# A change to a kernel

A Trainium2 kernel in Tile. Each change is traced through the code before it is run; then its result is given, and at the end why.

## The inputs

From the reference program:

~~~python
D_MODEL = 1024
BATCH = 1
SEQ = 256
DEPTH = 1
HEAD_DIM = 64
SB_HEADS = 8
MB_HEADS = 8
SB_WIDTH = SB_HEADS * HEAD_DIM
MB_WIDTH = MB_HEADS * HEAD_DIM
SB_QBLOCK = 128
MB_BLOCK = 256
MB_TOPK = 3
MB_QCHUNK = 64
REL_BUCKETS = 32
REL_MAX_DIST = 128
IN_WIDTH = 3 * SB_WIDTH + 3 * MB_WIDTH + 2 * D_MODEL
N_EXPERTS = 64
N_GROUPS = 8
TOPK_GROUPS = 4
TOPK_EXPERTS = 8
EXPERT_FF = 256
SHARED_FF = 256
ROUTED_SCALE = 2.5
MOE_ROW_BLOCK = 256
N_MOD = 6
EPS = 1e-6
NEG = -1e30
D_CONV = D_MODEL
CONV_WIDTH = 3
MLA_HEADS = 8
QK_NOPE = 128
QK_ROPE = 64
V_HEAD = 128
Q_LORA = 256
KV_LORA = 128
ROPE_THETA = 10000.0
Q_BLOCK = 128
MEM_LEN = 256
MEM_HEADS = 4
MEM_HEAD_DIM = D_MODEL // MEM_HEADS
N_EXPERTS_2 = 16
EXPERT_FF_2 = 1024
CAPACITY_FACTOR = 2
IN_COLS = 3 * D_CONV + Q_LORA + KV_LORA + QK_ROPE + 2 * D_MODEL
_drawn_inputs = setup_inputs
def setup_inputs(seed=0):
    out = dict(first_inputs(seed))
    for name, value in second_inputs(seed + 1).items():
        if name != "x":
            out[name + "_2"] = value
    return out
def setup_inputs(seed=0):
    import zlib
    import numpy as np
    out = dict(_drawn_inputs(seed))
    spreads = {}
    factors = {'norm_mix_g_2': 2.917,
     'conv_b_2': 4.249,
     'q_norm_g_2': 8.0,
     'kv_norm_g_2': 8.0,
     'b_gate_2': 8.0,
     'norm_mem_g_2': 8.0,
     'norm_memkv_g_2': 8.0,
     'norm_moe_g_2': 10.209,
     'norm_final_g_2': 8.031}
    for name, (base, spread) in spreads.items():
        noise = np.random.default_rng([zlib.crc32(name.encode()), seed]).standard_normal(out[name].shape)
        drawn = base * np.exp(spread * noise) if base else spread * noise
        out[name] = __import__('jax').numpy.asarray(drawn.astype(out[name].dtype))
    for name, factor in factors.items():
        out[name] = (out[name] * factor).astype(out[name].dtype)
    return out
~~~

## The kernel

This version passes the check below. Parts that the changes do not touch are left out, as marked.

~~~python
import math
from collections import deque
from contextlib import ExitStack, nullcontext
import numpy as np
import concourse.bass as bass
import concourse.tile as tile
from concourse import mybir
from concourse.masks import make_identity
F32 = mybir.dt.float32
F32R = mybir.dt.float32r
BF16 = mybir.dt.bfloat16
I32 = mybir.dt.int32
# ... lines 13 to 17 left out
P = 128
T = 256
D = 1024
KD = D // P
# ... lines 22 to 27 left out
def _group_pairs():
# ... lines 29 to 32 left out
    while s or p or q:
        g = []
        for lst in (p, p) if len(out) < 4 or (len(p) > 2 and len(out) % 2) or not q else (q, s if s else p):
            if lst:
                g.append(lst.pop(0))
        if g:
            out.append(g)
# ... lines 40 to 43 left out
    if TAP is not None and name in TAP:
        nc.sync.dma_start(TAP[name], ap)
def body(tc, I, out):
    nc = tc.nc
    ctx = ExitStack()
    const = ctx.enter_context(tc.tile_pool(name="const", bufs=1))
# ... lines 50 to 54 left out
    def bank(tag="d"):
        return banks["pool"].tile([P, 512], F32, name="ps_" + tag, tag=tag, bufs=banks["bufs"][tag])
    def big(slot, shape, dt, name):
        return const.tile(shape, dt, name=name, tag=f"m{slot}")
# ... lines 59 to 70 left out
    def add_lanes(*ids):
        lanes.extend(ids)
    def drop_lanes(*ids):
        for i in ids:
            lanes.remove(i)
    def load(src):
        w = ring_tile()
        w = w[:, :src.shape[-1]]
        nc.sync.dma_start(w, src)
        return w
# ... lines 81 to 84 left out
    vec = cload("vec", list(I["vec"].shape), eng=nc.sync)
# ... lines 86 to 103 left out
    before = const.tile([P, T], BF16, name="before")
    nc.gpsimd.memset(before, 1.0)
    nc.gpsimd.affine_select(out=before, in_=before, pattern=[[1, T]], base=0, channel_multiplier=-1,
                            compare_op=ALU.is_gt, fill=0.0)
    after = const.tile([64, 64], F32, name="after")
    nc.gpsimd.memset(after, 1.0)
    nc.gpsimd.affine_select(out=after, in_=after, pattern=[[-1, 64]], base=0, channel_multiplier=1,
                            compare_op=ALU.is_gt, fill=0.0)
# ... lines 112 to 122 left out
        ps = bank("t")
# ... lines 124 to 126 left out
    def rsqrt_of(pool, ms, width, after=None):
# ... lines 128 to 146 left out
        ps = bank(tag)
# ... lines 148 to 151 left out
    def order(late, early):
        tc.add_manual_dep(late.ins, early.ins.name,
# ... lines 154 to 192 left out
    class Split:
        def __init__(self, *slots):
            self.slots = deque(slots)
        def chunk(self, w, nk, ncols, eng=nc.vector):
            hs, ls = [], []
            n2 = max(nk // 2, 1)
            for u in range(nk // n2):
# ... lines 200 to 203 left out
                hs.append(hi.rearrange("p (k n) -> p k n", k=n2))
                ls.append(lo.rearrange("p (k n) -> p k n", k=n2))
            return (lambda k, a, b: hs[k // n2][:, k % n2, a:b]), (lambda k, a, b: ls[k // n2][:, k % n2, a:b])
        def feat(self, src, ah, al, ncols, nk, evac, loaded=None, eng=nc.vector):
            hv, lv = self.chunk(load(src) if loaded is None else loaded, nk, ncols, eng)
# ... lines 209 to 216 left out
        def tok(self, src, ah, al, ncols, nk, evac, loaded=None, eng=nc.vector):
            hv, lv = self.chunk(load(src) if loaded is None else loaded, nk, ncols, eng)
# ... lines 219 to 231 left out
    add_lanes(17, 18, 19, 20, 5, 6, 10, 12, 13)
# ... lines 233 to 237 left out
    def ada(ps, u, first, last, pair):
        for half in range(2):
            w = load(I["w_ada"][2 * pair + half]).rearrange("p (k n) -> p k n", k=4)
            for j in range(4):
                mm = nc.tensor.matmul(ps[32 * j:32 * j + 32], scz[:, 4 * half + j, 31 - u:63 - u], w[:, j],
                                 start=(first and half == 0), stop=(last and half == 1),
                                 tile_position=(0, 32 * j))
        return mm
# ... lines 246 to 257 left out
    wk = [load(I["w_mem_kv"][0])]
# ... lines 259 to 277 left out
    nc.gpsimd.affine_select(out=flip, in_=flip, pattern=[[1, P]], base=1 - P, channel_multiplier=1,
                            compare_op=ALU.is_equal, fill=0.0)
# ... lines 280 to 296 left out
    for i in range(4):
        mm = ada(ps_a, i, i == 0, i == 3, i)
        if i < 3:
            wk.append(load(I["w_mem_kv"][i + 1]))
# ... lines 301 to 306 left out
    for i in range(4):
        ps = bank("t")
        f = nc.tensor.matmul(ps, flip, relU[:, 2 * i:2 * i + 2].rearrange("p a n -> p (a n)"), start=True, stop=True)
        order(f, mm)
# ... lines 311 to 318 left out
    drop_lanes(5, 6, 10, 12, 13)
# ... lines 320 to 326 left out
    for nm, slot in (("sb", 3), ("mb", 4)):
# ... lines 328 to 348 left out
    pairs = iter(range(8))
    def more_ada():
        u = next(pairs, None)
# ... lines 352 to 365 left out
    nc.gpsimd.affine_select(out=ntri, in_=ntri, pattern=[[-1, P]], base=0, channel_multiplier=1,
                            compare_op=ALU.is_ge, fill=0.0)
# ... lines 368 to 375 left out
    def scores(lhs, rhs, n, i0, l0, nl, r0, nr, stop=True):
        pss = [bank("s").rearrange("p (h q) -> p h q", q=nr) for _ in range(2)]
        for i in range(n):
            for r in range(2):
                q = slice(64 * r, 64 * r + 64)
                nc.tensor.matmul(pss[r][:, i], lhs[q, i0 + i, l0:l0 + nl], rhs[q, i0 + i, r0:r0 + nr],
                                 start=(i == 0), stop=(stop and i == n - 1))
        return pss
    def softplus(ps, nq, name):
# ... lines 385 to 391 left out
        nc.gpsimd.affine_select(out=sp, in_=sp, pattern=[[0, 512 // nq], [1, nq]], base=0, channel_multiplier=-1,
                                compare_op=ALU.is_gt, fill=0.0)
        return sp
    def stick(ps, nq):
        a = (keep() if nq == P else aTs()).rearrange("p (h q) -> p h q", q=nq)
        nc.scalar.activation(a, ps, AF.Exp)
        nc.gpsimd.affine_select(out=a, in_=a, pattern=[[0, 512 // nq], [1, nq]], base=0, channel_multiplier=-1,
                                compare_op=ALU.is_gt, fill=0.0)
        return a
    def av(nm, v, j, a0, a1):
        ps = bank("t").rearrange("p (a t) -> p a t", a=2)
# ... lines 403 to 429 left out
    def mb_p(n, i0, qb):
        nk = P * (qb + 1)
        pss = scores(qk["q_mb"], qk["k_mb"], n, i0, qb * P, P, 0, nk)
        ps_ = []
        for r in range(2):
            s = pa.tile([P, n, nk], F32, name="mb_s", tag="t512", bufs=3)
            nc.vector.tensor_add(s, pss[r], bias[:, 2 * i0 + r:2 * (i0 + n - 1) + r + 1:2, T - nk:])
# ... lines 437 to 446 left out
            ps_.append(p)
# ... lines 448 to 450 left out
    for j in range(2):
        p1 = mb_p(2, 2 * j, 1)
        a0 = []
        for r in range(2):
# ... lines 455 to 460 left out
            a0.append(a)
        ps = bank("t").rearrange("p (h q) -> p h q", h=4)
# ... lines 463 to 468 left out
    add_lanes(10, 12, 13)
# ... lines 470 to 479 left out
    ps = bank("t")
# ... lines 481 to 494 left out
    for c in range(2):
        gts = []
        for u in range(2):
            gts.append(gmb().rearrange("p (a t) -> p a t", a=2))
# ... lines 499 to 507 left out
        ps = bank("t")
# ... lines 509 to 531 left out
    drop_lanes(10, 12, 13)
# ... lines 533 to 540 left out
    ps = bank("t").rearrange("p (b e) -> p b e", b=2)
# ... lines 542 to 553 left out
    for b in range(2):
        for q in range(2):
# ... lines 556 to 558 left out
            raws.append(ps)
# ... lines 560 to 601 left out
    nc.vector.tensor_tensor(sel, mr, mc, op=ALU.not_equal)
    selb = pm.tile([P, 2, 64], BF16, name="selb")
    nc.vector.tensor_copy(selb, sel)
    cc = pm.tile([64, 1], F32, name="cc")
    ps = bank("t").rearrange("p (u e) -> p u e", u=2)
    for b in range(2):
        nc.tensor.matmul(ps[:64, 0, :64], onesb[:, :64], selb[:, b], start=(b == 0), stop=(b == 1))
    for b in range(2):
        count_pe = nc.tensor.matmul(ps[:64, 1, :1], selb[:, b], onesb[:, :1], start=(b == 0), stop=(b == 1))
    nc.vector.tensor_copy(cc, ps[:64, 1, :1])
    crow = pm.tile([64, 64], F32, name="crow")
    nc.vector.tensor_copy(crow, ps[:64, 0, :64])
    gtr = pm.tile([64, 64], F32, name="gtr")
    nc.vector.tensor_scalar(gtr, crow, cc, 0.0, op0=ALU.is_gt, op1=ALU.add)
    same = pm.tile([64, 64], F32, name="same")
    nc.vector.tensor_scalar(same, crow, cc, 0.0, op0=ALU.is_equal, op1=ALU.add)
    nc.vector.tensor_mul(same, same, after)
    nc.vector.tensor_add(gtr, gtr, same)
    pos = pm.tile([64, 1], F32, name="pos")
    nc.vector.reduce_sum(pos, gtr, axis=AX)
    perm = pm.tile([64, 64], F32, name="perm")
    nc.vector.tensor_scalar(perm, iota[:64, :64], pos, 0.0, op0=ALU.is_equal, op1=ALU.add)
    permb = pm.tile([64, 64], BF16, name="permb")
    nc.vector.tensor_copy(permb, perm)
    ec = pm.tile([64, 2, 32], F32, name="ec")
    nc.vector.tensor_copy(ec[:, 0], iotac[:64].to_broadcast([64, 32]))
    nc.vector.tensor_copy(ec[:, 1], cc.to_broadcast([64, 32]))
    ps = bank("t").rearrange("p (u n) -> p u n", u=2)
    for u in range(2):
        idx_pe = nc.tensor.matmul(ps[:32, u, :64], ec[:, u], perm, start=True, stop=True)
    idx = pm.tile([1, 64], I32, name="idx")
    idx_dve = nc.vector.tensor_copy(idx, ps[:1, 0, :64])
    cso = pm.tile([1, 64], F32, name="cso")
    nc.vector.tensor_copy(cso, ps[:1, 1, :64])
    wt = pm.tile([P, 2, 64], F32, name="wt")
    nc.vector.tensor_mul(wt, score, sel)
    ws = pm.tile([P, 2], F32, name="ws")
    nc.vector.reduce_sum(ws, wt, axis=AX)
    nc.vector.reciprocal(ws, ws)
    for b in range(2):
        nc.vector.tensor_scalar(wt[:, b], wt[:, b], ws[:, b:b + 1], 2.5, op0=ALU.mult, op1=ALU.mult)
    ps = bank("t")
    nc.tensor.matmul(ps[:64, :T], selb[:, 0], before, start=True, stop=False)
    nc.tensor.matmul(ps[:64, P:T], selb[:, 1], before[:, :P], start=False, stop=True)
    ps2 = bank("t").rearrange("p (u t) -> p u t", u=2)
    for b in range(2):
        nc.tensor.transpose(ps2[:64, 0, b * P:(b + 1) * P], sel[:, b], ident)
        rank_pe = nc.tensor.transpose(ps2[:64, 1, b * P:(b + 1) * P], wt[:, b], ident)
    sw = pm.tile([64, 2, T], F32, name="sw")
    nc.vector.tensor_copy(sw, ps2[:64])
    selT, wT = sw[:, 0], sw[:, 1]
    rkT = pm.tile([64, T], F32, name="rkT")
    nc.vector.scalar_tensor_tensor(rkT, ps[:64, :T], 1.0, selT, op0=ALU.add, op1=ALU.mult)
    nc.vector.tensor_scalar(rkT, rkT, 1.0, 0.0, op0=ALU.subtract, op1=ALU.add)
    rkTb = pm.tile([64, T], BF16, name="rkTb")
    nc.vector.tensor_copy(rkTb, rkT)
    over = pm.tile([1, 64], F32, name="over")
    nc.vector.tensor_tensor(over, cso, caprow, op=ALU.is_gt)
    flag = pm.tile([1, 1], F32, name="flag")
    nc.vector.reduce_max(flag, over, axis=AX)
    flagi = pm.tile([1, 1], I32, name="flagi")
    nc.vector.tensor_copy(flagi, flag)
    ps = bank("t").rearrange("p (u b n) -> p u b n", u=2, b=2)
    for b in range(2):
        nc.tensor.matmul(ps[:, 0, b, :64], rkT[:, b * P:(b + 1) * P], perm, start=True, stop=True)
        nc.tensor.matmul(ps[:, 1, b, :64], wT[:, b * P:(b + 1) * P], perm, start=True, stop=True)
    rkS = pm.tile([P, 2, 64], F32, name="rkS")
    nc.vector.tensor_copy(rkS, ps[:, 0, :, :64])
    wS = pm.tile([P, 2, 64, 2], F32R, name="wS")
    nc.scalar.copy(wS[:, :, :, 0], ps[:, 1, :, :64])
    nc.vector.tensor_sub(wS[:, :, :, 1], ps[:, 1, :, :64], wS.bitcast(F32)[:, :, :, 0])
    capc = pm.tile([64, 1], F32, name="capc")
    lt = pm.tile([64, 2], F32, name="lt")
    nc.vector.tensor_scalar(lt[:, 0:1], pos, float(N1), float(CAP1 - CAP2), op0=ALU.is_lt, op1=ALU.mult)
    nc.vector.tensor_scalar(lt[:, 1:2], pos, float(N1 + N2), float(CAP2 - CAP4), op0=ALU.is_lt, op1=ALU.mult)
    nc.vector.tensor_add(capc, lt[:, 0:1], lt[:, 1:2])
    nc.vector.tensor_scalar(capc, capc, float(CAP4), 0.0, op0=ALU.add, op1=ALU.add)
    wov = pm.tile([64, T], F32, name="wov")
    nc.vector.scalar_tensor_tensor(wov, rkT, capc, wT, op0=ALU.is_ge, op1=ALU.mult)
    wov_d = dram.tile([64, T], F32, name="wov_d")
# ... lines 682 to 693 stand in the diff
        t = pe.tile([P, T], F32, name="sgt", tag="act")
        nc.vector.tensor_mul(t, ps[:, :T], r2row)
        if u == 0:
            nc.scalar.activation(sgl[:, a], t, AF.Silu, bias=b)
# ... lines 698 to 706 stand in the diff
        mem_v = big(5, [P, 2, D], F32, "mem_v")
        for c in range(4):
            w = wv[c].rearrange("p (k n) -> p k n", k=KD)
            for b in range(2):
                ps = bank("d")
# ... lines 712 to 717 stand in the diff
        w = load(I["w_down_sh"]).rearrange("p (f n) -> p f n", f=2)
        for j in range(4):
            ps = bank("d").rearrange("p (a t) -> p a t", a=2)
            for a in range(2):
# ... lines 722 to 727 stand in the diff
    def eload(tensor, reg, half):
        w = ring_tile()
        src = tensor[bass.ds(reg, 1)] if half is None else tensor[bass.ds(reg, 1), half]
        issued.append(nc.sync.dma_start(w, src.rearrange("e p n -> p (e n)")).ins)
# ... lines 732 to 737 stand in the diff
            cap = P // n
            for b in range(2):
                g_dve[:] = [nc.vector.tensor_tensor(
                    G[:, b, g].rearrange("p (e s) -> p e s", e=n),
                    iota[:, None, :cap].to_broadcast([P, n, cap]),
                    rkS[:, b, i0:i0 + n, None].to_broadcast([P, n, cap]), op=ALU.is_equal)]
        return G
    def expert_pair(groups, G):
        xg = big(xgs[0], [P, KD, 2 * P], F32, "xg")
        xgs.rotate(1)
        for q in range(KD // 2):
            ps = bank("g").rearrange("p (a s) -> p a s", a=2)
            for a in range(2):
                k = 2 * q + a
                for b in range(2):
                    m = G[:, b].rearrange("p g s -> p (g s)")
                    nc.tensor.matmul(ps[:, a], ht_hi[:, b, k * P:(k + 1) * P], m, start=(b == 0), stop=False)
# ... lines 755 to 764 stand in the diff
        regs, first = [], []
        for j in range(n):
            with tc.issue_after(issued[-8]) if len(issued) >= 8 else nullcontext():
                regs.append(nc.sync.value_load(idx[0:1, i0 + j:i0 + j + 1], min_val=0, max_val=63))
            first.append(eload(I["w_gu"], regs[j], 0))
        ps = bank("t")
        for j in range(n):
            c = permb[:, i0 + j:i0 + j + 1]
            nc.tensor.matmul(ps[cap * j:cap * (j + 1), :T],
                             bass.AP(tensor=c.tensor, offset=c.offset, ap=[c.ap[0], [0, cap]]), rkTb,
                             start=True, stop=True, **tp(j))
        S = pe.tile([P, T], F32R, name="S", tag="S")
        nc.vector.tensor_scalar(S, ps[:, :T], slotc(n), 0.0, op0=ALU.is_equal, op1=ALU.add)
        ps = bank("t")
        for b in range(2):
            nc.tensor.matmul(ps[:, :2 * n], G[:, b], wS[:, b, i0:i0 + n].rearrange("p e u -> p (e u)"),
                             start=(b == 0), stop=(b == 1))
        wsl = pe.tile([P, 1], F32, name="wsl", tag="wsl")
        if n > 1:
            wm = pe.tile([P, 2 * n], F32, name="wm", tag="wm")
            nc.vector.tensor_mul(wm, ps[:, :2 * n], own(n))
            nc.vector.reduce_sum(wsl, wm, axis=AX)
        else:
            nc.vector.reduce_sum(wsl, ps[:, :2], axis=AX)
        pg = bank("u")
        for half in range(2):
            ws = [w.rearrange("p (k n) -> p k n", k=4)
                  for w in (first if half == 0 else [eload(I["w_gu"], r, 1) for r in regs])]
            for k in range(4):
                for j in range(n):
# ... lines 795 to 802 stand in the diff
        nc.vector.scalar_tensor_tensor(act, pg[:, 256:], wsl, sl, op0=ALU.mult, op1=ALU.mult)
        pt = bank("t")
        for f in range(2):
            nc.tensor.transpose(pt[:, f * P:(f + 1) * P], act[:, f * P:(f + 1) * P], ident)
        aT = pe.tile([P, 2, P], F32, name="aT2", tag="aT2")
        nc.scalar.copy(aT.rearrange("p f s -> p (f s)"), pt[:, :256])
        wd = [eload(I["w_down_e"], r, None).rearrange("p (f n) -> p f n", f=2) for r in regs]
        yy = big(yys[0], [P, 2, D], F32R, "yy")
        yys.rotate(1)
        yh, yl = yy[:, 0], yy[:, 1]
        for h in range(2):
            py = bank("y")
            for f in range(2):
                for j in range(n):
                    nc.tensor.matmul(py[cap * j:cap * (j + 1)], aT[:, f, cap * j:cap * (j + 1)],
                                     wd[j][:, f, h * 512:(h + 1) * 512], start=(f == 0), stop=(f == 1), **tp(j))
            split(py, yh[:, h * 512:(h + 1) * 512], yl[:, h * 512:(h + 1) * 512])
        for q in range(KD // 2):
            ps = bank("c").rearrange("p (a t) -> p a t", a=2)
            for a in range(2):
                k = 2 * q + a
                nc.tensor.matmul(ps[:, a], yh[:, k * P:(k + 1) * P], S, start=True, stop=False)
                nc.tensor.matmul(ps[:, a], yl[:, k * P:(k + 1) * P], S, start=False, stop=True)
            if i0 == GROUP_PAIRS[0][0][0]:
# ... lines 827 to 860 stand in the diff
        for k in range(KD):
            nc.vector.scalar_tensor_tensor(h2[:, k], xT[:, k], A2[:, k:k + 1], r2row, op0=ALU.mult, op1=ALU.mult)
            nc.scalar.activation(h2[:, k], h2[:, k], AF.Identity, bias=B2[:, k:k + 1])
        with tc.For_i(0, 64, 1) as e:
            wc = pe.tile([P, 2], F32, name="wc", tag="wsl2")
            nc.sync.dma_start(wc, wov_d[bass.ds(e, 1)].rearrange("e (b p) -> p (e b)", p=P))
            ws = [eload(I["w_gu"], e, half).rearrange("p (k n) -> p k n", k=4) for half in range(2)]
            wd = eload(I["w_down_e"], e, None).rearrange("p (f n) -> p f n", f=2)
            aT = pe.tile([P, 2, T], F32, name="aTf", tag="yy")
            for b in range(2):
                pg = bank("u")
                for k in range(KD):
                    nc.tensor.matmul(pg, h2[:, k, b * P:(b + 1) * P], ws[k // 4][:, k % 4],
                                     start=(k == 0), stop=(k == KD - 1))
                sl = pe.tile([P, 256], F32, name="slf", tag="sl")
                nc.scalar.activation(sl, pg[:, :256], AF.Silu)
                act = pe.tile([P, 256], F32, name="actf", tag="act")
                nc.vector.scalar_tensor_tensor(act, pg[:, 256:], wc[:, b:b + 1], sl, op0=ALU.mult, op1=ALU.mult)
                pt = bank("t").rearrange("p (f s) -> p f s", f=2)
                for f in range(2):
                    nc.tensor.transpose(pt[:, f, :P], act[:, f * P:(f + 1) * P], ident)
                nc.vector.tensor_copy(aT[:, :, b * P:(b + 1) * P], pt[:, :, :P])
            for q in range(KD // 2):
                ps = bank("c").rearrange("p (a t) -> p a t", a=2)
                for a in range(2):
                    k = 2 * q + a
                    for f in range(2):
                        nc.tensor.matmul(ps[:, a], wd[:, f, k * P:(k + 1) * P], aT[:, f], start=(f == 0),
                                         stop=(f == 1))
                nc.vector.tensor_add(y1[:, 2 * q:2 * q + 2], ps, y1[:, 2 * q:2 * q + 2])
    del issued[:]
    for gp in GROUP_PAIRS[FB:]:
        expert_pair(gp, slots(gp))
    tap(nc, "y1", y1)
    b2.close()
    b3 = ExitStack()
    open_banks(b3, "b3", d=2, s=3, t=3)
    drop_lanes(2, 10, 11, 12, 13, 20)
    SP = Split(3, 4, 14)
    pb = b3.enter_context(tc.tile_pool(name="pb", bufs=1))
    cos2 = pb.tile([P, T], F32, name="cos2")
    nc.gpsimd.dma_start(cos2, I["cos"])
    sin2 = pb.tile([P, T], F32, name="sin2")
    nc.gpsimd.dma_start(sin2, I["sin"])
    fg = col("final_g", KD)
    fgm = pb.tile([P, KD], F32, name="fgm")
    nc.vector.tensor_mul(fgm, fg, col("norm_mix_g", KD))
    h_hi = big(8, [P, KD, T], F32R, "h_hi")
    h_lo = big(9, [P, KD, T], F32R, "h_lo")
    def scaled_split(k, g):
        nc.scalar.activation(h_hi[:, k], xT[:, k], AF.Copy, scale=g[:, k:k + 1])
        nc.vector.scalar_tensor_tensor(h_lo[:, k], xT[:, k], g[:, k:k + 1], h_hi.bitcast(F32)[:, k],
                                       op0=ALU.mult, op1=ALU.subtract)
    for k in range(KD):
        nc.vector.scalar_tensor_tensor(xT[:, k], y1[:, k], mod[:, 5, k:k + 1], xT[:, k], op0=ALU.mult, op1=ALU.add)
        scaled_split(k, fgm)
    acc, acc2 = [pb.tile([P, T], F32, name="acc", tag="acc", bufs=2) for _ in range(2)]
    squares(pb, acc, xT, range(KD))
    last = squares(pb, acc2, xT, range(KD), scale=fg, eng=nc.vector)
    r1 = rsqrt_of(pb, token_sums(acc), D, last)
    m2 = pb.tile([P, 2], F32, name="m2")
    nc.vector.tensor_mul(m2, r1, r1)
    nc.vector.tensor_mul(m2, m2, token_sums(acc2))
    r12 = rsqrt_of(pb, m2, D)
    nc.vector.tensor_mul(r12, r12, r1)
    r12r = rows(pb.tile([P, T], F32, name="r12r"), r12)
    rb = r12r[:, None, :].to_broadcast([P, 2, T])
    def rope(dst, ps, n, cs, sn):
        sw = t512().rearrange("p (a t) -> p a t", a=2)[:, :n]
        for q in range(4):
            o = 32 * (q ^ 1)
            (nc.scalar.copy if q % 2 else nc.vector.tensor_copy)(sw[32 * q:32 * q + 32], ps[o:o + 32])
        nc.vector.tensor_mul(dst, ps, cs[:, None, :].to_broadcast([P, n, T]))
        nc.gpsimd.tensor_mul(sw, sw, sn[:, None, :].to_broadcast([P, n, T]))
        nc.gpsimd.tensor_add(dst, dst, sw)
    t512 = quarters(7, "t512")
    tsm = quarters(2, "tsm")
    cq = tsm().rearrange("p (a t) -> p a t", a=2)
    SP.feat(I["w_in2"][12], h_hi, h_lo, 256, KD, lambda j, ps: nc.vector.tensor_mul(cq, ps, rb))
    ckv = pb.tile([P, 1, T], F32, name="ckv")
# ... lines 941 to 953 left out
    def conv():
        for c in range(4):
# ... lines 956 to 977 left out
            yield
            SP.feat(I["w_in2"][8 + c], h_hi, h_lo, 256, KD, ev_v)
            yield
            SP.feat(I["w_in2"][4 + c], h_hi, h_lo, 256, KD, ev_gb)
            yield
    cv = conv()
    for _ in range(2):
        next(cv)
# ... lines 986 to 995 left out
    next(cv)
# ... lines 997 to 1003 left out
    wk = load(I["w_ukv"])
# ... lines 1005 to 1012 left out
        nc.vector.reduce_max(m, ps, axis=AX)
# ... lines 1014 to 1031 left out
    for h in range(8):
        ps = bank("s").rearrange("p (b n) -> p b n", b=2)
# ... lines 1034 to 1038 left out
        next(cv, None)
# ... lines 1040 to 1044 left out
    for _ in cv:
# ... lines 1046 to 1052 left out
    add_lanes(13)
    for c in range(4):
        s = slice(2 * c, 2 * c + 2)
        gc_, gm_ = [t512().rearrange("p (a t) -> p a t", a=2) for _ in range(2)]
# ... lines 1057 to 1073 left out
    add_lanes(7, 20)
# ... lines 1075 to 1085 left out
    add_lanes(11, 12)
# ... lines 1087 to 1092 left out
        ps = bank("s").rearrange("p (b n) -> p b n", b=2)
# ... lines 1094 to 1140 left out
    ps = bank("t").rearrange("p (b e) -> p b e", b=2)
# ... lines 1142 to 1150 left out
    add_lanes(3, 4, 14, 6)
# ... lines 1152 to 1161 left out
    ps = bank("t")
# ... lines 1163 to 1185 left out
    ps = bank("t").rearrange("p (b e) -> p b e", b=2)
# ... lines 1187 to 1190 left out
    G = big(15, [P, 2, E2, C2E], F32R, "G2")
    for b in range(2):
        nc.vector.tensor_tensor(G[:, b], iota[:, None, :C2E].to_broadcast([P, E2, C2E]),
                                rkS[:, b, :, None].to_broadcast([P, E2, C2E]), op=ALU.is_equal)
    Gf = G.rearrange("p b e s -> p b (e s)")
# ... lines 1196 to 1198 left out
    ps = bank("t").rearrange("p (q n) -> p q n", q=4)
# ... lines 1200 to 1208 left out
    ps = bank("t").rearrange("p (e q) -> p e q", e=4)
# ... lines 1210 to 1227 left out
    xg = [(xga, xgb)[k // 4][:, k % 4] for k in range(KD)]
    for k in range(KD):
        ps = bank("g")
# ... lines 1231 to 1233 left out
        (nc.scalar.copy if k % 2 else nc.vector.tensor_copy)(xg[k], ps)
    add_lanes(8, 9, 1)
    y2 = big(2, [P, KD, T], F32, "y2")
    for e in range(E2):
        ps = bank("t")
# ... lines 1239 to 1244 left out
        for k in range(KD):
            w = load(I["w_gu2"][e, k])
            for j in range(4):
                nc.tensor.matmul(pg[32 * j:32 * j + 32], xg[k][:, 32 * e:32 * e + 32], w[:, 512 * j:512 * j + 512],
# ... lines 1249 to 1259 left out
        py = bank("y")
        for v in range(4):
            w = load(I["w_down2"][e, v]).rearrange("p (f n) -> p f n", f=2)
# ... lines 1263 to 1285 left out
    of = big(10, [P, KD, T], F32, "of")
# ... lines 1287 to 1317 left out
def layout(inp):
# ... lines 1319 to 1322 left out
    def addv(name, a):
        VEC[name] = sum(c.shape[1] for c in cols)
        cols.append(a)
# ... lines 1326 to 1377 left out
    o["w_up_sh"] = _chunks(g["w_up_sh"][0], KD, 256, True)[0]
    o["w_down_sh"] = _chunks(_perm_out(g["w_down_sh"][0]), 2, D, False)[0]
# ... lines 1380 to 1393 left out
def kernel(**inputs):
    import concourse.bacc as bacc
    from concourse.bass_utils import run_bass_kernel_spmd
# ... lines 1397 to 1406 left out
~~~

## The check

Each version is built for the chip and then run in the instruction-level simulator with its race detector on. The run must end, and the outputs must be finite and agree with the reference within bounds. A version can fail by a data race, a semaphore race, a deadlock, NaN or inf, wrong values, a read of memory that it has not written, or a refusal by the build. The simulator fills memory that was never written with NaN and refuses most reads of bytes that still belong to an earlier tile. Tile gives a tile its slot at its first write; tiles of one tag take their slots in the order in which the code first writes them, while other ready work may be reordered; a deadlock over slots is found when the kernel is built. The race detector takes semaphore waits and drains, with what follows from them, as order. Queue order serves between TensorE's matmuls and transposes, except in the row-tile case below; on another engine it does not order a compute instruction's write after an earlier compute instruction's read, whatever the distance. It also counts as data races, when nothing orders them, two engines on one PSUM bank and 32-partition quadrant, reads included; two matmuls from different row tiles of one tiling mode into one bank and quadrant; and two Pool instructions in which different Q7 cores both read or both write the same 16 partitions, the cores being counted from each operand's start partition. A wait on an engine's compute instruction covers its earlier compute instructions. Most reads of SBUF or PSUM bytes last written under another tensor's name are refused, padding included.

## Change 1, to the kernel above

~~~diff
--- before.py
+++ after.py
@@ -682,12 +682,11 @@
     nc.gpsimd.dma_start(wov_d, wov)
     sgl = pm.tile([P, 2, T], F32, name="sgl")
     sgb = pm.tile([P, 2, 2], F32, name="sgb")
-    def shared(u, a):
-        ps = bank("y")
+    def shared(ps, u, a):
         w = shw[u].rearrange("p (k n) -> p k n", k=KD)
         for k in range(KD):
             nc.tensor.matmul(ps[:, :T + 1], w[:, k, a * P:(a + 1) * P], hx[:, k], start=(k == 0), stop=(k == KD - 1))
-        return ps
+            yield
     def shared_act(u, a, ps):
         b = sgb[:, u, a:a + 1]
         nc.vector.tensor_copy(b, ps[:, T:T + 1])
@@ -698,9 +697,10 @@
         else:
             nc.vector.scalar_tensor_tensor(sgl[:, a], t, b, sgl[:, a], op0=ALU.add, op1=ALU.mult)
     shw = [load(I["w_gate_sh"])]
-    gate = [shared(0, 0)]
+    gate = [bank("y") for _ in range(2)]
+    list(shared(gate[0], 0, 0))
     with tc.issue_after(rank_pe.ins):
-        gate.append(shared(0, 1))
+        list(shared(gate[1], 0, 1))
     mem_v = None
     def values():
         nonlocal mem_v
@@ -712,6 +712,8 @@
                 for k in range(KD):
                     nc.tensor.matmul(ps[:, :256], hm[:, k, b * P:(b + 1) * P], w[:, k], start=(k == 0),
                                      stop=(k == KD - 1))
+                    if k < KD - 1:
+                        yield
                 nc.scalar.activation(mem_v[:, b, 256 * c:256 * c + 256], ps[:, :256], AF.Copy, scale=rmc[:, b:b + 1])
                 yield
     def shared_down():
@@ -722,6 +724,7 @@
                 o = (2 * j + a) * P
                 for f in range(2):
                     nc.tensor.matmul(ps[:, a], w[:, f, o:o + P], sgl[:, f], start=(f == 0), stop=(f == 1))
+                    yield
             nc.vector.tensor_add(y1[:, 2 * j:2 * j + 2], ps, y1[:, 2 * j:2 * j + 2])
     add_lanes(16)
     xgs, yys = deque((3, 4)), deque((14, 15))
@@ -732,6 +735,7 @@
         return w
     issued = []
     g_dve = []
+    todo = iter(())
     def slots(groups):
         G = pe.tile([P, 2, 2, P], F32R, name="G", tag="G")
         for g, (i0, n) in enumerate(groups):
@@ -755,10 +759,7 @@
                     nc.tensor.matmul(ps[:, a], ht_lo[:, b, k * P:(k + 1) * P], m, start=False, stop=(b == 1))
             nc.scalar.copy(xg[:, 2 * q:2 * q + 2], ps)
         for g, (i0, n) in enumerate(groups):
-            gate1 = expert_group(i0, n, G[:, :, g], xg[:, :, g * P:(g + 1) * P])
-            if g == 0:
-                first = gate1
-        return first
+            expert_group(i0, n, G[:, :, g], xg[:, :, g * P:(g + 1) * P])
     def expert_group(i0, n, G, xg):
         cap = P // n
         tp = lambda j: dict(tile_position=(0, cap * j)) if n > 1 else {}
@@ -795,8 +796,8 @@
                     mm = nc.tensor.matmul(pg[cap * j:cap * (j + 1)], xg[:, 4 * half + k, cap * j:cap * (j + 1)],
                                      ws[j][:, k], start=(half == 0 and k == 0), stop=(half == 1 and k == 3),
                                      **tp(j))
-                    if half == 0 and k == 0 and j == 0:
-                        gate1 = mm
+                with tc.issue_after(mm.ins):
+                    next(todo, None)
         sl = pe.tile([P, 256], F32, name="sl", tag="sl")
         nc.scalar.activation(sl, pg[:, :256], AF.Silu)
         act = pe.tile([P, 256], F32, name="act", tag="act")
@@ -827,34 +828,31 @@
                 nc.vector.tensor_copy(y1[:, 2 * q:2 * q + 2], ps)
             else:
                 nc.vector.tensor_add(y1[:, 2 * q:2 * q + 2], ps, y1[:, 2 * q:2 * q + 2])
-        return gate1
     G = slots(GROUP_PAIRS[0])
     with tc.issue_after(g_dve[0].ins):
         for a in range(2):
             shared_act(0, a, gate[a])
-    fill = {0: 1, 1: 1, 2: 1, 3: 1, 4: 3, 6: 4}
-    free = {1: (10,), 3: (11,), 4: (12,), 6: (13, 2)}
+    free = {0: (10,), 1: (11,), 2: (12,), 3: (13, 2)}
     def pieces():
         yield from values()
         shw.append(load(I["w_up_sh"]))
         for a in range(2):
-            shared_act(1, a, shared(1, a))
-            yield
-        shared_down()
+            ps = bank("d")
+            yield from shared(ps, 1, a)
+            shared_act(1, a, ps)
+        yield from shared_down()
     todo = pieces()
     add_lanes(5, 4, 15)
     for i, gp in enumerate(GROUP_PAIRS[:FB]):
-        first = expert_pair(gp, G)
+        expert_pair(gp, G)
         if i == 0:
             drop_lanes(5, 4, 15)
-        with tc.issue_after(first.ins):
-            for _ in range(fill.get(i, 0)):
-                next(todo, None)
         add_lanes(*free.get(i, ()))
         if i + 1 < FB:
             G = slots(GROUP_PAIRS[i + 1])
     for _ in todo:
         pass
+    todo = iter(())
     fl = nc.values_load(flagi[0:1, 0:1], min_val=0, max_val=1)
     with tc.If(fl > 0):
         h2 = big(xgs[0], [P, KD, T], F32, "h2")
~~~

### Trace

1. Hunks in order.
 - `shared(ps, u, a)` is now a generator that yields after each of 8 matmuls. The bank comes from the caller.
 - `gate` takes two `bank("y")` tiles first, then drains the generators.
 - `values()` yields after every matmul (bank `d`, `wv[c]`, `hm`) and writes `mem_v`, slot m5.
 - `shared_down` yields after each matmul (bank `d`, `sgl`, `y1`).
 - `todo = iter(())` is bound before `expert_group`, and the `first`/`gate1` returns go.
 - `expert_group` calls `next(todo, None)` under `issue_after(mm.ins)` once per `k`: 8 per group, 16 per pair.
 - `fill` goes, `free` becomes `{0: (10,), 1: (11,), 2: (12,), 3: (13, 2)}`, and the up projection moves to bank `d`.

2. Python names. `todo` is a local of `body`, bound before the first `expert_pair`, and `expert_group` only reads it. After the drain it is `iter(())`, so the pairs from `FB` on fill nothing. `mm` is bound by the `j` loop before it is used. No name is unbound.

3. Gate banks. Both `y` tiles were live together before the change too (`gate = [shared(0, 0)]`, then the append). First writes keep their order: gate[0], then gate[1]. Each chain has `start=(k == 0)` in its own tile. This closes.

4. Do interleaved accumulation groups lose partial sums? The Trainium skill's PSUM page says a first matmul clears the written bits of its whole bank over the quadrants it writes. The fillers use a `d` tile and the expert chain uses `pg = bank("u")`. Live tiles do not share a bank. In `shared_down`, a=0 finishes f=0,1 before a=1 starts in the same bank, and finished data is not cleared. Row tiles: the expert matmuls use `tile_position=(0, cap * j)` and the fillers contract over 128 rows, in other banks. This closes.

5. Yield count. `values()` has 4·2·(7+1) = 64 yields, 16 for each `c`. Pair 0 gives 16 calls, so `c`=0 ends exactly there and `free[0]` = 10 follows. Pairs 1, 2 and 3 end `c`=1, 2 and 3. If `wv[0..3]` sit in 10 to 13, those lanes are freed at the right time. The placement of `wv`, `hm` and `hx` is left out. If slot 2 held `hx` rather than `hm`, freeing it after pair 3 would be early, because `shared(ps, 1, a)` reads `hx` in calls 65 to 80. The printed lines do not settle that.

6. Slot 5. `mem_v = big(5, [P, 2, D], F32, "mem_v")` has tag m5. `add_lanes(5, 4, 15)` stands before the loop, and `drop_lanes(5, 4, 15)` comes only after `expert_pair(gp, G)` returns for i=0. Before the change, `next(todo)` first ran after that drop, so every ring tile in m5 came before `mem_v` in code. Now the calls run inside pair 0. Does `mem_v` get its first write while 5 is still a lane?

7. By hand, pair 0. `_group_pairs` takes `(p, p)` while `len(out) < 4`, so both groups have n=2.
 - Group 0: 2 loads in `first` (loads 1, 2), then calls 1 to 4 in half 0.
 - Loads 3, 4 for half 1, then calls 5 to 8. Call 8 issues the `k`=7 matmul of c=0, b=0, does not yield there, and runs `nc.scalar.activation(mem_v[:, b, ...], ...)`. That is the first write of `mem_v`.
 - Loads 5, 6: `wd` of group 0. Group 1: loads 7, 8 (`first`), 9, 10 (half 1), 11, 12 (`wd`).
 Eight ring loads follow the first write of `mem_v` in pair 0.

8. Which lanes do they take? The printed adds and drops leave 17, 18, 19, 20 and 16, then 5, 4, 15: eight lanes, plus any set in the left-out lines. `ring_tile` itself is left out. Any rotation over eight lanes puts one of loads 5 to 12 in slot 5. With `extend` at the tail and service from the head, lane 5 is load 6, the second `wd` of group 0. A few extra initial lanes only move it to load 7, 8 and so on, still inside 12. For lane 5 to be used only before the write, it would have to be among loads 1 to 4, ahead of at least five older lanes. The lane was added for use in this pair.

9. Consequence. Tag m5 has one slot (`const` has bufs=1). `mem_v` is first written at call 8 and takes it. The later ring tile in m5 must wait until `mem_v` is released, after all its accessors. Those include the writes for c=1, 2 and 3, which are traced in pairs 1 to 3, and the later readers. Can those run without load 6? Each `values()` matmul of pairs 1 to 3 is held by `issue_after(mm.ins)` behind an expert matmul of its pair. Those need a `u` bank and then the tags `act`, `sl` and `aT2`, which recycle. Group 0's `aT` is held until its `py` matmuls run, and they read `wd[j]`, the tile that waits for m5. The ring's other lanes also recycle, and loads come from one sync queue. So the chain is: load into m5 → release of `mem_v` → activation in pair 3 → expert matmul of pair 3 → release of group 0's tiles → `py` matmul → load into m5. It is a cycle.

10. Could the scheduler give the ring tile m5 first? Tiles of one tag are first written in the order in which the code writes them, and `mem_v` is written earlier in code. Reordering does not help.

11. Slots 4 and 15 for comparison. xg in slot 4 is first written in pair 1, after the drop. yy in slot 15 belongs to group 1 of pair 0, after its `wd` loads, which are the last of the twelve. Neither breaks, and the change moved neither.

12. Long-held ring tiles. `w_up_sh` is loaded at call 65, just after `first` of pair 4, and last read at call 80. If pair 4 is (quad, single), the loads in between are 4+4+1+1 = 10. The printed lanes then are 16 to 20, 10 to 13 and 2, ten in all. The tenth load would reuse the lane of `w_up_sh`, while calls 77 to 80 are ordered behind matmuls that read that tenth tile. This is a second possible cycle, dependent on left-out list lengths and initial lanes. For `w_down_sh` in pair 5, a (p, p) pair gives 8 loads, which fits.

13. Weighing. PSUM grouping, names and the yield counts close. The fault met first is slot m5: `mem_v` takes it in the middle of pair 0 while lane 5 is still handed to weights, so a weight load waits for a tile whose last writers stand behind that load. The `w_up_sh` ring wrap comes second and is only possible. The forecast is a deadlock over slots, found when the kernel is built. The remaining doubt is the left-out `ring_tile`.

Verdict before the run: it deadlocks (chance of passing: 6 in 100).

### Result

The version deadlocked.

~~~text
DeadlockException: Deadlock detected!
Tile w_3096 (needed by I-3097, InstDMACopy from kernel.py::734) is waiting for a slot of tag 'm5' of pool 'const' (bufs=1); all of that tag's slots are held by mem_v_3056.
Tile ps_g_3270 (needed by I-3271, InstMatmult from kernel.py::758) is waiting for a slot of tag 'g' of pool 'psum_b2' (bufs=1); all of that tag's slots are held by ps_g_3260.
Tile G_3814 (needed by I-3815, InstTensorTensor from kernel.py::744) is waiting for a slot of tag 'G' (without tag= or offset=, a tile's tag is its name) of pool 'pe' (bufs=2); all of that tag's slots are held by G_3254, G_3534.
If the tiles on a line above must be live at the same time, raise bufs= for their tag or give some of them another tag.
  line 1400, in kernel: with tile.TileContext(nc) as tc:
~~~

## Trying a fix

Steps 7 to 9 found it: line 734 is `eload`, `w_3096` waits for `m5`, held by `mem_v_3056`. Slot 5 must leave pair 0's lanes. Step 12's wrap is likely the same slip: shared weights must finish their reads within one group's eight calls, pair 5's down projection included.

~~~diff
--- before.py
+++ after.py
@@ -687,5 +687,6 @@
         for k in range(KD):
             nc.tensor.matmul(ps[:, :T + 1], w[:, k, a * P:(a + 1) * P], hx[:, k], start=(k == 0), stop=(k == KD - 1))
-            yield
+            if k % 2:
+                yield
     def shared_act(u, a, ps):
         b = sgb[:, u, a:a + 1]
@@ -725,5 +726,5 @@
                 for f in range(2):
                     nc.tensor.matmul(ps[:, a], w[:, f, o:o + P], sgl[:, f], start=(f == 0), stop=(f == 1))
-                    yield
+                yield
             nc.vector.tensor_add(y1[:, 2 * j:2 * j + 2], ps, y1[:, 2 * j:2 * j + 2])
     add_lanes(16)
@@ -843,9 +844,9 @@
         yield from shared_down()
     todo = pieces()
-    add_lanes(5, 4, 15)
+    add_lanes(4, 15)
     for i, gp in enumerate(GROUP_PAIRS[:FB]):
         expert_pair(gp, G)
         if i == 0:
-            drop_lanes(5, 4, 15)
+            drop_lanes(4, 15)
         add_lanes(*free.get(i, ()))
         if i + 1 < FB:
~~~

No weight load of pair 0 asks for `m5` any more. Up and down now take eight calls each, 65 to 72 and 73 to 80. At most four ring loads fall between each shared load and its last read, below the ten printed lanes. Pair 0 keeps seven printed lanes for twelve loads, which recycle. The left-out `ring_tile`, the PSUM buffer counts and what slot 2 holds remain the risk; a pass is likely. Chance of passing: 77 in 100.

The patched version passed the check.

The run bears out the repair as a whole; it was not run on a chip. Taking 5 out of `add_lanes` and `drop_lanes` cures the fault and gives up that lane for pair 0. The two `yield` hunks, which put two matmuls in each filler call of the up and down projections, rest on a guess at left-out group sizes and initial lanes. No run tested them alone, so the need for them is not proven. The "must" of the try goes further than step 12: for `w_down_sh` that step counts eight loads in a (p, p) pair and finds that they fit.

## Why change 1 failed

The deciding rule is given with the check: a tile takes its slot at its first write, and tiles of one tag are first written in code order. In a tag with one slot, a later tile waits for the release of the earlier one, after all its accessors. Before the change, the first `next(todo, None)` came after `drop_lanes(5, 4, 15)`, so no weight tile in that slot followed `mem_v`.

On a chip. The build stops while the instructions are being ordered, so no program exists and nothing reaches a chip.

The trace in hindsight. The forecast was right. Steps 6 to 9 decided it: `mem_v` first written at call 8, eight of the twelve loads still to come, eight printed lanes.

Step 8 rested on the left-out `ring_tile`; the message settles that a ring tile wanted `m5`. Step 9's chain is not printed in full. By their numbers, all after `mem_v_3056`, the tiles `G_3254`, `G_3534` and `G_3814` belong to pairs 1, 2 and 3. So the message shows pair 1 stopped at a bank of tag `g`, and pair 3's `G` waiting for those of pairs 1 and 2.

Step 12's `w_up_sh` wrap recounts correctly at 4+4+1+1 = 10 loads against ten printed lanes, but no run showed it. The patched version cannot settle it, because it shortens those reads to eight calls.

To carry over. When filler work moves to an earlier point, find the first write of each tile it creates and see whether its one-slot tag is still lent to a rotating ring there. If it is, check whether the tile's last accessors are ordered behind a load that would need that slot.
